# A change to a kernel

A Trainium2 kernel in Tile. Each change is traced through the code before it is run; then its result is given, and at the end why.

## The inputs

From the reference program:

~~~python
D_MODEL = 2048
BATCH = 1
SEQ = 256
DEPTH = 1
DEC_BATCH = 8
DEC_SEQ = 4
PAST_LEN = 2048
PAGE_SIZE = 128
HEAD_DIM = 128
HEADS_PER_GROUP = 4
GROUPS = ((128, 1), (512, 4), (2048, 16))
N_GROUPS = 3
N_ATT_HEADS = N_GROUPS * HEADS_PER_GROUP
ATT_WIDTH = N_ATT_HEADS * HEAD_DIM
ATT_OUT = HEADS_PER_GROUP * HEAD_DIM
BAND = 128
ATT_SCALE = HEAD_DIM ** -0.5
Q_BLOCK = 128
D_CONV = D_MODEL
CONV_W = 3
D_FF = 5632
LN_EPS = 1e-5
ALPHA = (2.0 * DEPTH) ** 0.25
BETA = (8.0 * DEPTH) ** -0.25
kernel_name = 'hybrid_shortconv_dilated_swa_convffn_step'
_drawn_inputs = setup_inputs
def setup_inputs(seed: int = 0) -> dict:
    key = jax.random.key(seed)
    ks = jax.random.split(key, 24)
    f32 = jnp.float32
    def nrm(k, shape, scale):
        return jax.random.normal(k, shape, f32) * scale
    col_scale = jnp.concatenate([jnp.full((sz,), sc, f32) for sz, sc in
                                 zip(_proj_sizes(), (BETA, 1.0, 1.0, 1.0, 1.0, BETA, 1.0, 1.0))])
    w_in = nrm(ks[0], (D_MODEL, sum(_proj_sizes())), D_MODEL ** -0.5) * col_scale
    kv_shape = lambda win: (DEC_BATCH, min(win, PAST_LEN), 2, HEADS_PER_GROUP, HEAD_DIM)
    return {
        'x_prompt': nrm(ks[1], (BATCH, SEQ, D_MODEL), 1.0),
        'x_sample': nrm(ks[2], (DEC_BATCH, DEC_SEQ, D_MODEL), 1.0),
        'state_conv_mix': nrm(ks[3], (DEC_BATCH, CONV_W - 1, D_CONV), 1.0),
        'cache_kv0': nrm(ks[4], kv_shape(GROUPS[0][0]), 1.0),
        'cache_kv1': nrm(ks[5], kv_shape(GROUPS[1][0]), 1.0),
        'cache_kv2': nrm(ks[6], kv_shape(GROUPS[2][0]), 1.0),
        'state_conv_ffn': nrm(ks[7], (DEC_BATCH, CONV_W - 1, D_FF), 1.0),
        'w_in': w_in,
        'w_conv_mix': nrm(ks[8], (CONV_W, D_CONV), CONV_W ** -0.5),
        'w_branch_a': nrm(ks[9], (D_CONV, D_MODEL), BETA * D_CONV ** -0.5),
        'w_branch_b': nrm(ks[10], (ATT_OUT, D_MODEL), BETA * ATT_OUT ** -0.5),
        'w_out': nrm(ks[11], (D_MODEL, D_MODEL), BETA * D_MODEL ** -0.5),
        'ln1_g': 1.0 + nrm(ks[12], (D_MODEL,), 0.02),
        'ln1_b': nrm(ks[13], (D_MODEL,), 0.02),
        'w_up': nrm(ks[14], (D_MODEL, 2 * D_FF), BETA * D_MODEL ** -0.5),
        'w_conv_ffn': nrm(ks[15], (CONV_W, D_FF), CONV_W ** -0.5),
        'w_down': nrm(ks[16], (D_FF, D_MODEL), BETA * D_FF ** -0.5),
        'ln2_g': 1.0 + nrm(ks[17], (D_MODEL,), 0.02),
        'ln2_b': nrm(ks[18], (D_MODEL,), 0.02),
    }
def setup_inputs(seed=0):
    import zlib
    import numpy as np
    out = dict(_drawn_inputs(seed))
    spreads = {}
    factors = {'ln1_g': 7.991, 'ln1_b': 7.592, 'ln2_g': 8.015, 'ln2_b': 8.047}
    for name, (base, spread) in spreads.items():
        noise = np.random.default_rng([zlib.crc32(name.encode()), seed]).standard_normal(out[name].shape)
        drawn = base * np.exp(spread * noise) if base else spread * noise
        out[name] = __import__('jax').numpy.asarray(drawn.astype(out[name].dtype))
    for name, factor in factors.items():
        out[name] = (out[name] * factor).astype(out[name].dtype)
    return out
~~~

## The kernel

This version passes the check below. Parts that the changes do not touch are left out, as marked.

~~~python
import math
from contextlib import ExitStack
import numpy as np
import concourse.bass as bass
import concourse.tile as tile
from concourse import mybir
from concourse._compat import with_exitstack
F32 = mybir.dt.float32
F32R = mybir.dt.float32r
AF = mybir.ActivationFunctionType
ALU = mybir.AluOpType
AX = mybir.AxisListType
PSUM = bass.MemoryType.PSUM
P = 128
D = 2048
KD = D // P
SEQ = 256
NB, NT = 8, 4
NS = NB * NT
T = SEQ + NS
H = T // 2
HG = H + 1
HX = 2 * HG + 2
FF = 5632
KF = FF // P
HK = KD // 2
THIRDS = (8, 16, 8, 12)
NG, NH = 3, 4
DIL = (1, 4, 16)
BAND = 128
SCALE = P**-0.5
EPS = 1e-5
ALPHA = 2.0**0.25
UW = SEQ + 2 + NB * (NT + 2)
YW = UW - 2
BIG = 1e30
SW = NG * P + NG * NS
NC = 4
NI = SEQ // NC
NW = P // NC
NQ = P // 32
N_NEW = NT + NG - 1
MB = 1 + 2 + 2
SLOPE = [[float(np.float32(2.0 ** (-8.0 * (g * NH + j + 1) / (NG * NH)))) for j in range(NH)] for g in range(NG)]
C_ID = 0
C_SB = C_ID + P
C_BM = C_SB + SW
C_TM = C_BM + NB * NS
C_M0 = C_TM + NT
C_M1 = C_M0 + NG * P
C_W = C_M1 + NG * 2 * P
R_WCM = 0
R_WCF = R_WCM + KD * 3
R_LN = R_WCF + KF * 3
R_SM = R_LN + 4 * KD
R_SF = R_SM + KD * 2 * NB
R_W = R_SF + KF * 2 * NB
NB_QKV = 3 * NG * NH
N_CT = 18
N_REST = 48
N_PIECE = 2
N_WARM = 16
PACE = 12, 13
LATER = 3
N_MOVES = 7
N_MOVES_TWO = 9
N_LATE = 3
N_PAUSE = 5
SUM_R = 0, 1, 2, 3
SUM_ALL = 15, 4, 5, 6, 7, 12, 13, 14
AHEAD = 5
PLAIN = range(8, 12)
PLAIN_DVE = 8
OUT_ORDER = (0, 1), (1, 1), (8, 1), (2, 1), (3, 1), (9, 1), (15, 1), (4, 2), (10, 1), (6, 2), (12, 2), (14, 1), (11, 1)
N_FILL = 6
TWO = slice(0, H), slice(H, T)
MEAN_HI, MEAN_LO, DEV_HI, DEV_LO = range(0, P, 32)
@with_exitstack
def layer_kernel(ctx: ExitStack, tc: tile.TileContext, ins, outs):
    nc = tc.nc
    pe, dve, act, pool, sp = nc.tensor, nc.vector, nc.scalar, nc.gpsimd, nc.sync
    big = ctx.enter_context(tc.tile_pool(name="big", bufs=1))
    wp = ctx.enter_context(tc.tile_pool(name="wp", bufs=3))
    wk = ctx.enter_context(tc.tile_pool(name="wk", bufs=2))
    ps = ctx.enter_context(tc.tile_pool(name="ps", bufs=5, space=PSUM))
    uid = [0]
    def nm(s):
        uid[0] += 1
        return f"{s}_{uid[0]}"
    def sb(pl, shape, tag, dt=F32, bufs=None):
        return pl.tile(shape, dt, tag=tag, name=nm(tag), bufs=bufs)
    def acc(half=H):
        return sb(ps, [P, half, 2], "acc")
    def h2(ap):
        return ap.rearrange("p (h a) -> p h a", h=2)
    def h3(ap):
        return ap.rearrange("p k (h a) -> p k h a", h=2)
    def t2(ap):
        return ap.rearrange("p (a h) -> p h a", h=2)
    def att(cols=512):
        return sb(ps, [P, cols], "att", bufs=2)
    def f32(ap):
        return ap.bitcast(F32)
    loads = [0]
    w_load = [None]
    steps_on, pause = [False], [0]
    no_sync = mybir.DependencyInfo(mybir.DependencyClass.NoSync, mybir.DependencyReason.DATA)
    def behind(i, after):
        tc.add_manual_dep(i.ins, after.ins.name, no_sync, reason="pace")
    copies = [(outs["o_rest"][n], ins["rest"][n]) for n in range(N_REST)]
    copies += [(outs["o_" + c][n], ins[c][n]) for n in range(N_CT) for c in ("ck", "cv")]
    def copy_rest(after):
        if copies:
            behind(sp.dma_start(*copies.pop()), after)
    w_split = []
    def half_block(st, k0, n):
        hi = sb(wp, [P, HK, P], "whi", F32R, bufs=4)
        lo = sb(wp, [P, HK, P], "wlo", F32R, bufs=4)
        w_split[:] = split(hi[:, :n, :], lo[:, :n, :], st[:, k0 : k0 + n, :])
        return hi, lo, n
    def weight_list():
# ... lines 122 to 138 left out
    def prepare():
        src, nk = next(w_left, (None, 0))
        if nk == 0:
            return
        st = sb(wp, [P, KD, P], "wst")
        src = src.rearrange("p (k c) -> p k c", c=P)
        loads[0] += 1
        for k0 in range(0, nk, HK if loads[0] == 1 else nk):
            k = slice(k0, k0 + (HK if loads[0] == 1 else nk))
            d = sp.dma_start(st[:, k, :], src[:, k])
        n = loads[0]
        w_load[0] = d
        if n >= 20 and n % 10 in (0, 3, 7):
            copy_rest(d)
        w_ready.append([half_block(st, k0, min(HK, nk - k0)) for k0 in range(0, nk, HK)])
    last_mm = [None]
    prompt = [None, 0]
    soon = []
    all_heads = [False]
    n_moves = [N_MOVES]
    def some_moves(n):
        for _ in range(n):
            if soon:
                soon.pop(0)()
    def prompt_step():
        some_moves(N_LATE if all_heads[0] else n_moves[0])
        if prompt[0]:
            prompt[1] -= 1
            if prompt[1] <= 0:
                prompt[1] = next(prompt[0], None)
                if prompt[1] is None:
                    prompt[0] = None
    def product(x):
        w = w_ready.pop(0)
        if not w_ready:
            prepare()
        if pause[0]:
            pause[0] -= 1
        elif steps_on[0]:
            next(steps, None)
        o = acc(x[0].shape[-1])
        mms(o, w, x)
        prompt_step()
        return o.rearrange("p a h -> p h a")
    def mms(out, w, x):
        nk = sum(n for _, _, n in w)
        k = 0
        for hi, lo, n in w:
            for c in range(n):
                xh_k, xl_k = (t[:, k].rearrange("p h a -> p a h") for t in x)
                pe.matmul(out, hi[:, c, :], xh_k, start=k == 0, stop=False)
                pe.matmul(out, hi[:, c, :], xl_k, start=False, stop=False)
                last_mm[0] = pe.matmul(out, lo[:, c, :], xh_k, start=False, stop=k == nk - 1)
                k += 1
    def split(hi, lo, src):
        return act.copy(hi, src), dve.tensor_tensor(lo, src, f32(hi), ALU.subtract)
# ... lines 195 to 198 left out
    o = sb(ps, [P, T], "acc")
    for _ in range(N_WARM):
# ... lines 201 to 213 left out
    for k0 in range(0, KD, N_PIECE):
# ... lines 215 to 223 left out
    for k0 in range(0, KD, N_PIECE):
        k = slice(k0, k0 + N_PIECE)
        h = slice(k0 % HK, k0 % HK + N_PIECE)
        parts = (
            (xh[:, k, :, :H], xl[:, k, :, :H], xs[:, k].rearrange("p k (a h) -> p k h a", h=2)),
            (w_two_hi[:, :, k], w_two_lo[k0 // HK][:, :, h], w_two[:, :, k]),
            (w_one_hi[k0 // HK][:, h], w_one_lo[k0 // HK][:, h], w_one[:, k]),
        )
# ... lines 232 to 242 left out
        for before, i in zip(row, row[1:]):
# ... lines 244 to 249 left out
        def first_w(lo, b, k):
            if b < 2:
                return w_two_lo[k // HK][:, b, k % HK] if lo else w_two_hi[:, b, k]
            return (w_one_lo if lo else w_one_hi)[k // HK][:, k % HK]
        before = None
        for k0 in range(0, KD, N_PIECE):
# ... lines 256 to 271 left out
    def pa_take(n):
        pa_at[0] += n
        return pa[:, pa_at[0] - n : pa_at[0]]
# ... lines 275 to 286 left out
    def in_q(at, n):
        return xs_flat[:, at : at + n * P].rearrange("p (b k) -> p b k", k=P)
# ... lines 289 to 314 left out
    def in_a_row(row):
        for before, i in zip(row, row[1:]):
            behind(i, before)
    def turned(out, src, n_in=P, n_out=P):
        for b in range(0, n_in, 32):
            for a in range(0, n_out, 32):
                behind(dve.transpose(out[b : b + 32, :, a : a + 32], src[a : a + 32, :, b : b + 32]), w_split[1])
            yield
    o_next = []
    def far_keys(h, g):
        at = (1 + h) * P + (g - 1) * NI
        return slice(at, at + (1 + h) * NW)
# ... lines 327 to 330 left out
            po = sb(ps, [P, SEQ], "acc")
# ... lines 332 to 347 left out
    def squares(out, src):
        behind(dve.transpose(out, src), w_split[1])
    def move(quadrants, out, src, on_dve=False):
        if len(set(quadrants)) == 1:
            pool.tensor_copy(out, src)
        elif on_dve:
            soon.append(lambda: behind(dve.tensor_copy(out, src), w_split[1]))
        else:
            soon.append(lambda: behind(act.copy(out, src), w_split[0]))
    def moved(out, src, on_dve=False):
        for a in range(0, P, 32):
            for b in range(0, P, 32):
                move((a, b), out[b : b + 32, :, a : a + 32], src[a : a + 32, :, b : b + 32], on_dve)
# ... lines 361 to 366 left out
            second = sb(ps, [P, 512], *(("att", F32, 2), ("long", F32, 1), ("acc",))[n])
# ... lines 368 to 389 left out
    def no_keys():
        pool.memset(s_half[0][:, P:].rearrange("p (g k) -> p g k", g=NG - 1)[:, :, NW:], -BIG)
    def softmax(j, s3):
# ... lines 393 to 402 left out
        for h in range(2):
# ... lines 404 to 408 left out
            dve.tensor_scalar_mul(s[h], s[h], st[:, 3:4])
    def values(vT):
        squares(v_squares[:, :2], vT[:, 0, :SEQ].rearrange("p (b k) -> p b k", b=2))
        for g in range(1, NG):
            squares(
                v_squares[:, 2:, (g - 1) * NI : g * NI].rearrange("p c (h i) -> p c h i", i=32),
                vT[:, g, :SEQ].rearrange("p (h i c) -> p c h i", h=2, c=NC),
            )
    def weights(p):
        some_moves(len(soon))
        squares(s_squares, s_all)
        moved(p, s_squares)
    def early_head(j, vT):
        values(vT)
        moved(v_three[j], v_squares)
        yield 1
# ... lines 425 to 439 left out
    def last_head(head, vT):
        s3 = score_row([head])
        softmax(head[0], s3[0])
        values(vT)
        moved(late_v, v_squares)
        yield 1
        weights(late_p)
        yield 2
        o_next.append((head[0], late_v, late_p))
    dd_all = sb(big, [P, KD * T], "dd")
    kv = dd_all[:, : 2 * 2 * NG * T].rearrange("p (b c g t) -> p b c g t", b=2, c=2, g=NG)
    sw = [dd_all[:, 2 * 2 * NG * T :], sb(wk, [P, (NB + 1) * NH * NS], "sw", bufs=1)]
# ... lines 452 to 455 left out
    halves = [dd_all[:, n : n + n_half] for n in ((MB + 2 + NC) * P, (MB + 2 + NC) * P + n_half)]
    def far_tile(tile, w, sums, b):
        n = NH // 2
        rows = slice(b * NT, (b + 1) * NT)
        for h in range(2):
            j = slice(h * n, (h + 1) * n)
            t = tile[:, h * n_half : (h + 1) * n_half]
            yield t, t, w[:, j, rows], sums[:, j, :, rows].rearrange("p j q t -> p j t q")
    def near_tile(tile, w, sums, t, b0):
        n = NB // 4
        for h in range(2):
            b = slice(b0 + h * n, b0 + (h + 1) * n)
            yield (
                halves[h], tile[:, h * n_half : (h + 1) * n_half],
                w.rearrange("p j (b t) -> p t b j", t=NT)[:, t, b],
                sums.rearrange("p j q (b t) -> p t b j q", t=NT)[:, t, b],
            )
    def weighted(part, on_act):
        out, t, w, _ = part
        n = w.shape[1], w.shape[2], P
        o, t = (a.rearrange("p (a b c) -> p a b c", a=n[0], b=n[1]) for a in (out, t))
        if on_act:
            for a in range(n[0]):
                for b in range(n[1]):
                    behind(act.activation(o[:, a, b], t[:, a, b], AF.Copy, scale=w[:, a, b : b + 1]), w_split[0])
            return
        behind(pool.tensor_tensor(o, t, w.unsqueeze(3).broadcast_to([P, *n]), ALU.mult), w_split[1])
    def folded(part):
        t, _, _, out = part
        behind(dve.tensor_reduce(
            out, t.rearrange("p (a b q c) -> p a b q c", a=out.shape[1], b=out.shape[2], c=32), AX.X, ALU.add,
            apply_transpose=True,
        ), w_split[1])
    def in_quadrants(out, src, same=None):
# ... lines 490 to 520 left out
        def by_row(t):
            return t.rearrange("p (j r) -> p j r", j=NH)
# ... lines 523 to 525 left out
        def key_spread(g):
            n_g = 1 if g == 0 else NG - 1
            src = (sw[1] if g == 0 else sw[0])[:, : n_g * n_sum].rearrange("p (g j q r) -> p g j q r", g=n_g, j=NH, q=NQ)
            out = key_parts[:, :, g : g + n_g].rearrange("p a g (j r) -> p a g j r", j=NH)
            in_quadrants(lambda to, a: out[to, a], lambda at, q: src[at, :, :, q])
        def key_sum():
            behind(
                dve.tensor_reduce(
                    by_key.rearrange("p (g r) -> p g r", g=NG), key_parts.rearrange("p a g r -> p g r a"),
                    AX.X, ALU.add,
                ), w_split[1],
            )
        def new_products(first, n):
            for k in range(first, first + n):
                g = max(0, k - NT + 1)
                o, q, new = at_new[:, k - first], q_s[:, g], k_s[:, g]
                if g == 0:
                    o, q, new = (t.rearrange("p j (b t) -> p j b t", t=NT) for t in (o, q, new))
                    new = new[:, :, :, k : k + 1].broadcast_to([P, NH, NB, NT])
                behind(pool.tensor_tensor(o, q, new, ALU.mult), w_split[1])
        def new_fold(first, n):
            behind(dve.tensor_reduce(
                by_class[:, first : first + n].rearrange("p k j -> p (k j)"),
                at_new[:, :n].rearrange("p k j r -> p (k j) r"), AX.X, ALU.add, apply_transpose=True,
            ), w_split[1])
        def new_spread():
            in_quadrants(
                lambda to, a: new_parts[to, a], lambda at, j: by_class[at, :, j],
            )
        def last_output():
            some_moves(len(soon))
            all_heads[0] = True
            row = output_row()
            in_a_row([last_mm[0]] + row)
        def by_fours(blocks):
            todo = blocks()
            return lambda: next(todo, None)
        def scores_by_row():
            yield from turned(*(t[:, : NG * P].rearrange("p (g k) -> p g k", g=NG) for t in (s, by_key)))
# ... lines 565 to 577 left out
        def weights_by_key():
            blocks = sw[1][:, : NG * P].rearrange("p (g k) -> p g k", k=P)
            for b in range(0, P, 32):
                yield from turned(sT[b : b + 32], blocks[:, :, b : b + 32], 32)
        def weights_over():
            yield from turned(w_over, w_new.unsqueeze(2).broadcast_to([P, N_NEW, P]))
        def new_keys():
            for k in range(N_NEW):
                if k < NT:
                    w = w_over[:, k].rearrange("p (j b t) -> p j b t", j=NH, t=NT)
                    v = v_s[:, :, 0].rearrange("p j (b t) -> p j b t", t=NT)[:, :, :, k : k + 1].broadcast_to(
                        [P, NH, NB, NT]
                    )
                else:
                    w, v = by_row(w_over[:, k]), v_s[:, :, 1 + k - NT]
                behind(pool.tensor_tensor(w, w, v, ALU.mult), w_split[1])
        def new_sum():
            behind(dve.tensor_reduce(o_new, w_over.rearrange("p k r -> p r k"), AX.X, ALU.add), w_split[1])
        def of_all(g):
            a, b = (t.rearrange("p j q r -> p (j q r)") for t in (sums_v[0], sums_v[g]))
            behind((dve if g == NG - 1 else pool).tensor_tensor(a, a, b, ALU.add), w_split[1])
        def spread():
            in_quadrants(
                lambda to, a: by_row(o_parts[to, a]), lambda at, q: sums_v[0][at, :, q], lambda to: by_row(o_new[to])
            )
        def output():
            behind(dve.tensor_reduce(o_s, o_parts.rearrange("p a r -> p r a"), AX.X, ALU.add), w_split[1])
            split(*(h3(t)[:, :, :, P:] for t in (ybh, ybl)), o_s.rearrange("p (j a h) -> p j h a", j=NH, h=2))
        todo = {}
        def at(n, what, *args):
            todo.setdefault(n, []).append((what, args))
        tiles = {}
        def load(which, n):
            tiles[which, n] = t = sb(wk, [P, 2048], "cache", bufs=3)
            behind(sp.dma_start(t, ins[which][n]), w_load[0])
        parts = {}
        def multiply(u, h, which, n, t):
            w, sums = (q_s, sums_k) if which == "ck" else (sT.rearrange("p g (j r) -> p g j r", j=NH), sums_v)
            if h:
                pass
            elif n < 2:
                parts[u] = list(near_tile(tiles[which, n], w[:, 0], sums[0], t, n * NB // 2))
            else:
                g, b = 1 + (n - 2) // NB, (n - 2) % NB
                parts[u] = list(far_tile(tiles[which, n], w[:, g], sums[g], b))
            weighted(parts[u][h], h == 1)
        def fold(u, h):
            folded(parts[u][h])
# ... lines 626 to 709 left out
    def conv_in(u, state):
        pool.memset(u[:, 0:2], 0.0)
        tail = u[:, SEQ + 2 :].rearrange("p (b r) -> p b r", b=NB)
        pool.tensor_copy(tail[:, :, 0:2], prm[:, state : state + 2 * NB].rearrange("p (b r) -> p b r", b=NB))
        return u[:, 2 : SEQ + 2], tail[:, :, 2:]
    def conv(u, w0):
        y = sb(wk, [P, YW], "cy", bufs=2)
        act.activation(y, u[:, :YW], AF.Copy, scale=prm[:, w0 : w0 + 1])
        for i in (1, 2):
            dve.scalar_tensor_tensor(y, u[:, i : i + YW], prm[:, w0 + i : w0 + i + 1], y, ALU.mult, ALU.add)
        return y
    def of_tokens(p, s):
        return t2(p), s.rearrange("p b (r h) -> p h b r", h=2)
    def of_halves(t):
        return t[:, :, :P], t[:, :, P:].rearrange("p h (b r) -> p h b r", b=NB)
    def last_rows(dst, u):
        pool.tensor_copy(dst[:, 0:2], u[:, SEQ : SEQ + 2])
        return pool.tensor_copy(
            dst[:, 2:].rearrange("p (b r) -> p b r", b=NB),
            u[:, SEQ + 2 :].rearrange("p (b r) -> p b r", b=NB)[:, :, NT:],
        )
    def gated(out, y, o, add=None):
        yt = y[:, SEQ : SEQ + NB * (NT + 2)].rearrange("p (b r) -> p b r", b=NB)
        for a, b, c in zip(of_halves(h2(out)), of_tokens(y[:, :SEQ], yt[:, :, 2:]), of_halves(o)):
            if add is None:
                dve.tensor_tensor(a, b, c, ALU.mult)
            elif len(a.shape) == 3:
                dve.scalar_tensor_tensor(a, c, add, b, ALU.add, ALU.mult)
            else:
                for h in range(2):
                    dve.scalar_tensor_tensor(a[:, h], c[:, h], add, b[:, h], ALU.add, ALU.mult)
# ... lines 741 to 766 left out
    for _ in steps:
# ... lines 768 to 771 left out
    for i in range(KD):
        pg = product(x)
        sg = sb(wk, [P, T], "h", bufs=2)
        act.activation(h2(sg), pg, AF.Sigmoid)
        o = product((h3(ybh), h3(ybl)))
        m = sb(wk, [P, T], "ya", bufs=2)
        dve.tensor_tensor(h2(m), h2(sg), o, ALU.mult)
        pool.tensor_tensor(m, m, ma[:, i], ALU.add)
        split(mxh[:, i], mxl[:, i], m)
    dd = sb(big, [P, KD, T], "dd")
    lw = sb(wk, [P, 7, T], "cache", bufs=3)
    def by_token(out, src):
        dve.tensor_reduce(out, src.rearrange("p (k c) -> p k c", c=32), AX.X, ALU.add, apply_transpose=True)
    def over_partitions(out, src):
        dve.transpose(
            out.rearrange("p (k c) -> p k c", c=32), src.unsqueeze(2).broadcast_to([P, src.shape[1], 32])
        )
    class Norm:
        def __init__(self, g, b, tail):
            self.g, self.b, self.tail = g, b, tail
            self.s1, self.s2, self.c = (lw[:, k] for k in range(3))
        def first(self, d):
            n = T // 32
            sums, own, p = lw[:, 3, :n], lw[:, 4, :n], lw[:, 5]
            by_token(sums, d)
            for q in range(NQ):
                act.activation(own[q * 32 : (q + 1) * 32], sums[:32], AF.Copy, scale=1.0 / 32)
            over_partitions(p, own)
            act.copy(h2(self.c) if self.tail else self.c, t2(p) if self.tail else p)
            dve.tensor_tensor(d, d, p, ALU.subtract)
        def add(self, i, d):
            last = i == KD - 1
            q = self.s2 if i == 0 else sb(wk, [P, T], "cy", bufs=2)
            for at in TWO if last and self.tail else (slice(0, T),):
                act.activation(q[:, at], d[:, at], AF.Square)
            i_sum = None
            if i == 0:
                i_sum = pool.tensor_copy(self.s1, d)
            elif not last or not self.tail:
                pool.tensor_tensor(self.s1, self.s1, d, ALU.add)
                i_sum = pool.tensor_tensor(self.s2, self.s2, q, ALU.add)
            if i == KD - 2:
                act.activation(lw[:, 3, 0:1], q[:, 0:1], AF.Abs_reciprocal_sqrt)
            if i == KD - 2 and self.tail:
                self.w = w = sb(big, [P, 4, T], "ybl", F32R)
                split(w[:, 0:2], w[:, 2:4], lw[:, 0:2])
            if last and not self.tail:
                n = 2 * T // 32
                sums, total = lw[:, 3, :n], lw[:, 5, :n]
                parts = lw[:, 4, : NQ * n].rearrange("p (a k) -> p a k", a=NQ)
                both = lw[:, 0:2].rearrange("p s t -> p (s t)")
                by_token(sums, both)
                in_quadrants(lambda to, a: parts[to, a], lambda at, q: sums[at])
                dve.tensor_reduce(total, parts.rearrange("p a k -> p k a"), AX.X, ALU.add)
                dve.tensor_scalar_mul(total, total, 1.0 / D)
                over_partitions(both, total)
                self.p1, self.p2 = self.s1, self.s2
            elif last:
                self.p1 = att(T)
                self.p2 = att(T), sb(ps, [P, T], "long", bufs=1)
                row = [last_mm[0]]
                for k in range(0, 4, 2):
                    row.append(pe.matmul(self.p1, ones_d, self.w[:, k], start=k == 0, stop=False))
                for o, at in zip(self.p2, TWO):
                    for k in range(1, 4, 2):
                        row.append(pe.matmul(o[:, :H], ones_d, self.w[:, k, at], start=k == 1, stop=False))
                row.append(pe.matmul(self.p1, f32(ones_d), d, start=False, stop=True))
                for o, at in zip(self.p2, TWO):
                    row.append(pe.matmul(o[:, :H], f32(ones_d), q[:, at], start=False, stop=True))
                in_a_row(row)
                last_mm[0] = row[-1]
            return i_sum
        def at(self, c, i):
            return prm[:, c + i : c + i + 1]
        def finish(self):
            mu, v, r, t = (lw[:, k] for k in range(3, 7))
            act.copy(mu, self.p1)
            act.activation(t, self.p1, AF.Square)
            dve.scalar_tensor_tensor(v, self.p2, EPS, t, ALU.add, ALU.subtract)
            act.activation(r, v, AF.Abs_reciprocal_sqrt)
            dve.tensor_tensor(t, r, r, ALU.mult)
            dve.scalar_tensor_tensor(t, t, -0.5, v, ALU.mult, ALU.mult)
            dve.scalar_tensor_tensor(r, t, 1.5, r, ALU.add, ALU.mult)
            dve.scalar_tensor_tensor(mu, mu, -1.0, r, ALU.mult, ALU.mult)
            self.r, self.nmr = r, mu
        def factors(self, w):
            g, b = (prm[:, c : c + KD] for c in (self.g, self.b))
            n = KD // 4
            for i in range(0, KD, n):
                k = slice(i, i + n)
                f = sb(wk, [P, n, P], "sw", F32R, bufs=1)
                pool.memset(f32(f), 0.0)
                act.activation(f[:, :, MEAN_HI], g[:, k], AF.Copy, scale=-1.0)
                act.activation(f[:, :, MEAN_LO], g[:, k], AF.Copy, scale=-1.0)
                dve.scalar_tensor_tensor(
                    f[:, :, MEAN_HI + 1], g[:, k], -1.0, f32(f[:, :, MEAN_HI]), ALU.mult, ALU.subtract
                )
                act.copy(f[:, :, DEV_HI], b[:, k])
                act.copy(f[:, :, DEV_LO], b[:, k])
                dve.tensor_tensor(f[:, :, DEV_HI + 1], b[:, k], f32(f[:, :, DEV_HI]), ALU.subtract)
                yield
                p = att(n * P).rearrange("p (k c) -> p k c", k=n)
                for _ in turned(p, f32(f)):
                    pass
                yield
                act.copy(w[:, k], p)
        def prepare(self, i, d, hi, lo):
            return act.activation(hi, d, AF.Copy, scale=self.at(self.g, i)), dve.scalar_tensor_tensor(
                lo, d, self.at(self.g, i), f32(hi), ALU.mult, ALU.subtract
            )
        def finish_out(self, dh, dl, d_plain, w, rows, d_last, g_last, y, out):
            mu, t, r = (lw[:, k] for k in range(2, 5))
            mean = self.p1
            halves = [(at, o[:, :H], o[:, H:]) for at, o in zip(TWO, self.p2)]
            in_act = [act.activation(t[:, at], mean[:, at], AF.Square) for at in TWO]
            def lower(at, src):
                return dve.tensor_tensor(rows[at : at + 32], src[at : at + 32], f32(rows[at : at + 32]), ALU.subtract)
            in_act.append(act.copy(rows[: MEAN_LO + 32], mean[: MEAN_LO + 32]))
            in_dve = [
                dve.scalar_tensor_tensor(v, v, EPS, t[:, at], ALU.add, ALU.subtract) for at, v, _ in halves
            ]
            in_dve.append(lower(MEAN_LO, mean))
            in_act += [act.activation(r0, v, AF.Abs_reciprocal_sqrt) for _, v, r0 in halves]
            in_act += [act.activation(t[:, at], r0, AF.Square) for at, _, r0 in halves]
            in_act.append(act.copy(mu, mean))
            in_dve += [
                dve.scalar_tensor_tensor(t[:, at], t[:, at], -0.5, v, ALU.mult, ALU.mult) for at, v, _ in halves
            ]
            in_dve += [
                dve.scalar_tensor_tensor(r[:, at], t[:, at], 1.5, r0, ALU.add, ALU.mult) for at, _, r0 in halves
            ]
            in_pe = [last_mm[0]]
            idle = sb(ps, [P, T], "acc")
            def fill(n):
                in_pe.extend(pe.matmul(idle, ident_r, dh[:, 0], start=True, stop=True) for _ in range(n))
            def parts(i):
                o = sb(ps, [P, T], "acc")
                if i == KD - 1:
                    in_pe.append(pe.matmul(o, g_last, d_last, start=True, stop=False))
                else:
                    in_pe.append(pe.matmul(o, ident_r, dh[:, i], start=True, stop=False))
                    in_pe.append(pe.matmul(o, ident_r, dl[:, i], start=False, stop=False))
                return o
            def product_r(i, o):
                in_dve.append(dve.tensor_tensor(y[:, i], o, r, ALU.mult))
            in_pool = []
            def on_pool(i, b, op):
                k = d_plain[:, i - PLAIN[0]]
                in_pool.append(pool.tensor_tensor(k, k, b, op))
            for i in PLAIN:
                on_pool(i, mu, ALU.subtract)
                on_pool(i, r, ALU.mult)
            def plain_on_dve(i):
                in_dve.append(dve.tensor_scalar(
                    y[:, i], d_plain[:, i - PLAIN[0]], self.at(self.g, i), self.at(self.b, i), ALU.mult, ALU.add
                ))
            early = [(i, parts(i)) for i in SUM_R]
            in_pe += [pe.matmul(o, w[:, i], rows, start=False, stop=True) for i, o in early]
            fill(N_FILL)
            dev = mean
            for n, (i, o) in enumerate(early):
                if n == 2:
                    in_dve += [dve.tensor_tensor(dev[:, at], v, r[:, at], ALU.mult) for at, v, _ in halves]
                    i_dev = act.copy(rows[DEV_HI:], dev[DEV_HI:])
                product_r(i, o)
                if n == 2:
                    plain_on_dve(PLAIN_DVE)
            in_dve.append(lower(DEV_LO, dev))
            def complete(i, o):
                in_pe.append(pe.matmul(o, w[:, i], rows, start=False, stop=True))
                product_r(i, o)
            late = [(i, parts(i)) for i in SUM_ALL[:AHEAD]]
            for o in late[: AHEAD - 1]:
                complete(*o)
            for n, i in enumerate(SUM_ALL[AHEAD:], AHEAD - 1):
                late.append((i, parts(i)))
                complete(*late[n])
            complete(*late[-1])
            for k0, n in OUT_ORDER:
                for i in range(k0, k0 + n):
                    if i in SUM_R:
                        in_act.append(act.activation(y[:, i], y[:, i], AF.Identity, bias=self.at(self.b, i)))
                        if i == SUM_R[1]:
                            in_act.append(i_dev)
                    elif i in PLAIN and i != PLAIN_DVE:
                        in_act.append(act.activation(
                            y[:, i], d_plain[:, i - PLAIN[0]], AF.Identity, bias=self.at(self.b, i),
                            scale=self.at(self.g, i),
                        ))
                sp.dma_start(out[:, k0 : k0 + n, :], y[:, k0 : k0 + n, :])
            for row in (in_act, in_dve, in_pool, in_pe):
                in_a_row(row)
    n1 = Norm(R_LN, R_LN + KD, False)
    for i in range(KD):
        o = product((h3(mxh), h3(mxl)))
        xf = sb(wk, [P, T], "h", bufs=2)
        pool.tensor_tensor(h2(xf), f32(x[0][:, i]), f32(x[1][:, i]), ALU.add)
        if i == 0:
            dve.scalar_tensor_tensor(h2(dd[:, i]), h2(xf), ALPHA, o, ALU.mult, ALU.add)
            n1.first(dd[:, i])
            for c in range(2):
                split(xh[:, :, c, H], xl[:, :, c, H], prm[:, R_LN + c * KD : R_LN + (c + 1) * KD])
        else:
            dve.scalar_tensor_tensor(xf, xf, ALPHA, n1.c, ALU.mult, ALU.subtract)
            dve.tensor_tensor(h2(dd[:, i]), h2(xf), o, ALU.add)
        act.activation(x[0][:, i], h2(dd[:, i]), AF.Copy, scale=n1.at(n1.g, i))
        dve.scalar_tensor_tensor(
            x[1][:, i], h2(dd[:, i]), n1.at(n1.g, i), f32(x[0][:, i]), ALU.mult, ALU.subtract
        )
        n1.add(i, dd[:, i])
    n1.finish()
    def normed(o):
        w = sb(wk, [P, 2], "wgb", bufs=2)
        act.copy(w, o[:, :, H])
        t = sb(wk, [P, T], "h", bufs=2)
        dve.tensor_tensor(h2(t), o[:, :, :H], h2(n1.r), ALU.mult)
        dve.scalar_tensor_tensor(t, n1.nmr, w[:, 0:1], t, ALU.mult, ALU.add)
        return h2(t), w[:, 1:2]
    cf = sb(big, [P, KF, 2 + 2 * NB], "qk_s")
    f = 0
    n2 = Norm(R_LN + 2 * KD, R_LN + 3 * KD, True)
    n2_w = sb(wk, [P, KD, P], "cache", F32R, bufs=3)
    factors = n2.factors(n2_w)
    ident_r = sb(big, [P, P], "v_s", F32R)
    act.copy(ident_r, ident)
    sums = []
    for part, nf in enumerate(THIRDS):
        gh = sb(big, [P, KD, T], "yah", F32R)
        gl = sb(big, [P, KD, T], "yal", F32R)
        for k in range(nf):
            pa = product(x_gb if part == 0 else x)
            u = sb(wk, [P, UW + 2], "u", bufs=2)
            up, us = conv_in(u[:, :UW], R_SF + f * 2 * NB)
            if part == 0:
                pa, b1 = normed(pa)
                for a, b in zip(of_tokens(up, us), of_halves(pa)):
                    act.activation(a, b, AF.Identity, bias=b1)
            else:
                for a, b in zip(of_tokens(up, us), of_halves(pa)):
                    act.copy(a, b)
            i_rows = last_rows(cf[:, f], u[:, :UW])
            y = conv(u, R_WCF + f * 3)
            act.activation(y, y, AF.Silu)
            pb = product(x_gb if part == 0 else x)
            gf = sb(wk, [P, T], "ya", bufs=2)
            if part == 0:
                gated(gf, y, *normed(pb))
            else:
                gated(gf, y, pb)
            last_split = split(gh[:, k], gl[:, k], gf)
            f += 1
            if part == 1:
                next(factors, None)
            if part == 0:
                for i in range(k * KD // nf, (k + 1) * KD // nf):
                    with tc.issue_after(i_rows.ins):
                        pool.tensor_tensor(dd[:, i], dd[:, i], n1.r, ALU.mult)
                        pool.tensor_tensor(dd[:, i], dd[:, i], n1.nmr, ALU.add)
                    act.activation(dd[:, i], dd[:, i], AF.Identity, bias=n1.at(n1.b, i), scale=n1.at(n1.g, i))
        if f == KF:
            sp.dma_start(outs["o_cf"].rearrange("p (k r) -> p k r", k=KF), cf)
        if f == KF:
            dh, dl = (sb(big, [P, KD, T], n, F32R) for n in ("xh", "xl"))
            n2_rows = sb(big, [P, T], "ybh", F32R)
            pool.memset(f32(n2_rows[DEV_HI:]), 0.0)
            g_last = sb(wk, [P, P], "ya", bufs=2)
            act.activation(g_last, ident, AF.Copy, scale=n2.at(n2.g, KD - 1))
            d_plain = sb(wk, [P, len(PLAIN), T], "sw", bufs=1)
        for i in range(KD):
            o = product((h3(gh), h3(gl)))
            if part == 0:
                for i_x, *before in zip(split(x[0][:, i], x[1][:, i], h2(dd[:, i])), last_split, w_split):
                    for b in before:
                        behind(i_x, b)
                dve.scalar_tensor_tensor(h2(dd[:, i]), h2(dd[:, i]), ALPHA, o, ALU.mult, ALU.add)
            elif f < KF:
                dve.tensor_tensor(h2(dd[:, i]), h2(dd[:, i]), o, ALU.add)
            else:
                if i > 0:
                    i_c = pool.tensor_tensor(dd[:, i], dd[:, i], n2.c, ALU.subtract)
                    if i > 2:
                        behind(i_c, sums[i - 3])
                by_sum = i not in PLAIN
                d = sb(wk, [P, T], "h", bufs=2) if by_sum else d_plain[:, i - PLAIN[0]]
                for a in (slice(0, H // 2), slice(H // 2, H)) if i == KD - 1 else (slice(0, H),):
                    dve.tensor_tensor(
                        d.rearrange("p (a h) -> p a h", h=2)[:, a], dd[:, i].rearrange("p (h a) -> p a h", h=2)[:, a],
                        o.rearrange("p h a -> p a h")[:, a], ALU.add,
                    )
                if i == 0:
                    n2.first(d)
                sums.append(n2.add(i, d))
                if by_sum and i < KD - 1:
                    n2.prepare(i, d, dh[:, i], dl[:, i])
    yf = sb(big, [P, KD, T], "yah")
    y_out = outs["o_y"].rearrange("p (k t) -> p k t", k=KD)
    n2.finish_out(dh, dl, d_plain, n2_w, n2_rows, d, g_last, yf, y_out)
def _constants():
    c = np.zeros((P, C_W), np.float32)
    c[:, C_ID : C_ID + P] = np.eye(P)
    for g in range(NG):
        for qb, base in ((0, C_M0), (1, C_M1)):
            nk = P * (qb + 1)
            dist = qb * P + np.arange(P)[:, None] - np.arange(nk)[None, :]
            ok = (dist >= 0) & (dist % DIL[g] == 0) & (dist <= BAND * DIL[g])
            c[:, base + g * nk : base + (g + 1) * nk] = np.where(ok, dist, BIG)
    slopes = np.array(SLOPE, np.float64)
    row = np.arange(P)
    rj, rb, rt = row // NS, row % NS // NT, row % NT
    for g in range(NG):
        i = np.arange(P)
        if g == 0:
            dist = P + rt[:, None] - i[None, :]
            ok = dist <= BAND
        else:
            dist = np.broadcast_to(DIL[g] * (P - i)[None, :], (P, P))
            ok = np.ones((P, P), bool)
        v = -slopes[g][rj][:, None] * dist / SCALE
        c[:, C_SB + g * P : C_SB + (g + 1) * P] = np.where(ok, v, -BIG)
        kb, kt = np.arange(NS) // NT, np.arange(NS) % NT
        dist = rt[:, None] - kt[None, :]
        ok = (rb[:, None] == kb[None, :]) & ((dist >= 0) if g == 0 else (dist == 0))
        v = -slopes[g][rj][:, None] * dist * DIL[g] / SCALE
        c[:, C_SB + NG * P + g * NS : C_SB + NG * P + (g + 1) * NS] = np.where(ok, v, -BIG)
    bm = (np.arange(NB)[:, None] == (np.arange(NS) // NT)[None, :]).astype(np.float32)
    c[:, C_BM : C_BM + NB * NS] = bm.reshape(1, -1)
    c[:, C_TM : C_TM + NT] = rt[:, None] == np.arange(NT)[None, :]
    return c
def _blocks(w, order=None):
    k, n = w.shape
    b = w.reshape(k // P, P, n // P, P).transpose(2, 1, 0, 3)
    if order is not None:
        b = b[order]
    return np.ascontiguousarray(b).reshape(-1, P, k)
def _by_feature(a, k):
    a = a.reshape(-1, k, P)
    return a.transpose(2, 1, 0).reshape(P, -1)
def _shapes():
    return {
        "o_y": (P, KD * T),
        "o_k": (NH, P, NG * T),
        "o_v": (NH, P, NG * T),
        "o_cm": (P, KD * (2 + 2 * NB)),
        "o_cf": (P, KF * (2 + 2 * NB)),
        "o_ck": (N_CT, P, 2048),
        "o_cv": (N_CT, P, 2048),
        "o_rest": (N_REST, P, 2048),
    }
def _lay_out(i):
    a = {k: np.asarray(v) for k, v in i.items()}
    x = np.concatenate([a["x_prompt"].reshape(SEQ, D), a["x_sample"].reshape(NS, D)])
    nd, na = KD, NG * NH
    q0, k0, v0, ga, gb = 3 * nd, 3 * nd + na, 3 * nd + 2 * na, 3 * nd + 3 * na, 4 * nd + 3 * na
    order = []
    for j in range(NH):
        for g in range(NG):
            order += [q0 + g * NH + j]
    for j in range(NH):
        for g in range(NG):
            order += [o + g * NH + j for o in (k0, v0)]
    for n in range(nd):
        order += [n, 2 * nd + n, nd + n]
    order += [ga + n for n in range(nd)] + [gb + n for n in range(nd)]
    up = []
    for n in range(KF):
        up += [n, KF + n]
    wd, k0 = [], 0
    for nf in THIRDS:
        w = a["w_down"][k0 * P : (k0 + nf) * P].reshape(nf, P, KD, P)
        wd.append(w.transpose(2, 1, 0, 3).reshape(KD, P, nf * P))
        k0 += nf
    c0 = a["cache_kv0"].reshape(2, 4, P, 2, NH, P)
    c1 = a["cache_kv1"].reshape(NB, P, 4, 2, NH, P)
# ... lines 1145 to 1172 left out
def _collect(r):
    y = r["o_y"].reshape(P, KD, T).transpose(2, 1, 0).reshape(T, D)
    def rows(o, k):
        o = o.reshape(P, k, 2 + 2 * NB).transpose(2, 1, 0).reshape(2 + 2 * NB, k * P)
        return o[:2].reshape(1, 2, k * P), o[2:].reshape(NB, 2, k * P)
    cm_p, cm_s = rows(r["o_cm"], KD)
    cf_p, cf_s = rows(r["o_cf"], KF)
    kv = np.stack([r[n].reshape(NH, P, NG, T).transpose(2, 3, 0, 1) for n in ("o_k", "o_v")], axis=2)
# ... lines 1181 to 1189 left out
    def old(n):
        k = ck[n : n + NB].reshape(NB, P, NH, 4, P).transpose(0, 4, 3, 2, 1)
        v = cv[n : n + NB].reshape(NB, P, NH, 4, P).transpose(0, 1, 3, 2, 4)
        return np.stack([k, v], axis=3)
# ... lines 1194 to 1212 left out
def kernel(**inputs):
# ... lines 1214 to 1217 left out
    for name, a in _lay_out(inputs).items():
        a = np.ascontiguousarray(a)
        arrays[f"in_{name}"] = a
        ins[name] = nc.dram_tensor(f"in_{name}", a.shape, F32, kind="ExternalInput").ap()
    for name, shape in _shapes().items():
        outs[name] = nc.dram_tensor(f"out_{name}", shape, F32, kind="ExternalOutput").ap()
# ... lines 1224 to 1229 left out
~~~

## The check

Each version is built for the chip and then run in the instruction-level simulator with its race detector on. The run must end, and the outputs must be finite and agree with the reference within bounds. A version can fail by a data race, a semaphore race, a deadlock, NaN or inf, wrong values, a read of memory that it has not written, or a refusal by the build. The simulator fills memory that was never written with NaN and refuses most reads of bytes that still belong to an earlier tile. Tile gives a tile its slot at its first write; tiles of one tag take their slots in the order in which the code first writes them, while other ready work may be reordered; a deadlock over slots is found when the kernel is built.

## Change 1, to the kernel above

~~~diff
--- before.py
+++ after.py
@@ -66,13 +66,13 @@
 N_MOVES_TWO = 9
 N_LATE = 3
 N_PAUSE = 5
-SUM_R = 0, 1, 2, 3
-SUM_ALL = 15, 4, 5, 6, 7, 12, 13, 14
-AHEAD = 5
-PLAIN = range(8, 12)
-PLAIN_DVE = 8
-OUT_ORDER = (0, 1), (1, 1), (8, 1), (2, 1), (3, 1), (9, 1), (15, 1), (4, 2), (10, 1), (6, 2), (12, 2), (14, 1), (11, 1)
-N_FILL = 6
+POOL_R = 8, 9
+DVE_R = 0, 1, 2, 3
+POOL_ALL = 10, 11, 12
+DVE_ALL = 4, 5, 6, 7, 13, 14, 15
+LATE = 4, 10, 5, 11, 6, 7, 12, 13, 14, 15
+BEGIN = {5: 13, 6: 14}
+OUT_ORDER = (0, 1), (1, 1), (8, 1), (4, 1), (5, 2), (2, 1), (7, 1), (9, 3), (12, 4), (3, 1)
 TWO = slice(0, H), slice(H, T)
 MEAN_HI, MEAN_LO, DEV_HI, DEV_LO = range(0, P, 32)
 @with_exitstack
@@ -879,8 +879,8 @@
             return act.activation(hi, d, AF.Copy, scale=self.at(self.g, i)), dve.scalar_tensor_tensor(
                 lo, d, self.at(self.g, i), f32(hi), ALU.mult, ALU.subtract
             )
-        def finish_out(self, dh, dl, d_plain, w, rows, d_last, g_last, y, out):
-            mu, t, r = (lw[:, k] for k in range(2, 5))
+        def finish_out(self, dh, dl, w, rows, d_last, g_last, y, out):
+            dev, t, r, v = (lw[:, k] for k in range(2, 6))
             mean = self.p1
             halves = [(at, o[:, :H], o[:, H:]) for at, o in zip(TWO, self.p2)]
             in_act = [act.activation(t[:, at], mean[:, at], AF.Square) for at in TWO]
@@ -888,76 +888,64 @@
                 return dve.tensor_tensor(rows[at : at + 32], src[at : at + 32], f32(rows[at : at + 32]), ALU.subtract)
             in_act.append(act.copy(rows[: MEAN_LO + 32], mean[: MEAN_LO + 32]))
             in_dve = [
-                dve.scalar_tensor_tensor(v, v, EPS, t[:, at], ALU.add, ALU.subtract) for at, v, _ in halves
+                dve.scalar_tensor_tensor(v[:, at], s, EPS, t[:, at], ALU.add, ALU.subtract) for at, s, _ in halves
             ]
             in_dve.append(lower(MEAN_LO, mean))
-            in_act += [act.activation(r0, v, AF.Abs_reciprocal_sqrt) for _, v, r0 in halves]
+            in_act += [act.activation(r0, v[:, at], AF.Abs_reciprocal_sqrt) for at, _, r0 in halves]
             in_act += [act.activation(t[:, at], r0, AF.Square) for at, _, r0 in halves]
-            in_act.append(act.copy(mu, mean))
             in_dve += [
-                dve.scalar_tensor_tensor(t[:, at], t[:, at], -0.5, v, ALU.mult, ALU.mult) for at, v, _ in halves
+                dve.scalar_tensor_tensor(t[:, at], t[:, at], -0.5, v[:, at], ALU.mult, ALU.mult) for at in TWO
             ]
             in_dve += [
                 dve.scalar_tensor_tensor(r[:, at], t[:, at], 1.5, r0, ALU.add, ALU.mult) for at, _, r0 in halves
             ]
+            in_pool = [pool.tensor_tensor(dev, v, r, ALU.mult)]
             in_pe = [last_mm[0]]
-            idle = sb(ps, [P, T], "acc")
-            def fill(n):
-                in_pe.extend(pe.matmul(idle, ident_r, dh[:, 0], start=True, stop=True) for _ in range(n))
-            def parts(i):
-                o = sb(ps, [P, T], "acc")
+            sums = {}
+            def parts(i, *home):
+                sums[i] = o = sb(ps, [P, T], *(home or ("acc",)))
                 if i == KD - 1:
                     in_pe.append(pe.matmul(o, g_last, d_last, start=True, stop=False))
                 else:
                     in_pe.append(pe.matmul(o, ident_r, dh[:, i], start=True, stop=False))
                     in_pe.append(pe.matmul(o, ident_r, dl[:, i], start=False, stop=False))
-                return o
-            def product_r(i, o):
-                in_dve.append(dve.tensor_tensor(y[:, i], o, r, ALU.mult))
-            in_pool = []
-            def on_pool(i, b, op):
-                k = d_plain[:, i - PLAIN[0]]
-                in_pool.append(pool.tensor_tensor(k, k, b, op))
-            for i in PLAIN:
-                on_pool(i, mu, ALU.subtract)
-                on_pool(i, r, ALU.mult)
-            def plain_on_dve(i):
-                in_dve.append(dve.tensor_scalar(
-                    y[:, i], d_plain[:, i - PLAIN[0]], self.at(self.g, i), self.at(self.b, i), ALU.mult, ALU.add
-                ))
-            early = [(i, parts(i)) for i in SUM_R]
-            in_pe += [pe.matmul(o, w[:, i], rows, start=False, stop=True) for i, o in early]
-            fill(N_FILL)
-            dev = mean
-            for n, (i, o) in enumerate(early):
-                if n == 2:
-                    in_dve += [dve.tensor_tensor(dev[:, at], v, r[:, at], ALU.mult) for at, v, _ in halves]
-                    i_dev = act.copy(rows[DEV_HI:], dev[DEV_HI:])
-                product_r(i, o)
-                if n == 2:
-                    plain_on_dve(PLAIN_DVE)
+            def by_rows(i):
+                in_pe.append(pe.matmul(sums[i], w[:, i], rows, start=False, stop=True))
+            def bias(i):
+                in_act.append(act.activation(y[:, i], y[:, i], AF.Identity, bias=self.at(self.b, i)))
+            def times_r(i):
+                if i in POOL_R + POOL_ALL:
+                    in_act.append(act.copy(y[:, i], sums[i]))
+                    in_pool.append(pool.tensor_tensor(y[:, i], y[:, i], r, ALU.mult))
+                else:
+                    in_dve.append(dve.tensor_tensor(y[:, i], sums[i], r, ALU.mult))
+            for i in POOL_R + DVE_R[:3]:
+                parts(i)
+            for i in POOL_R + DVE_R[:3]:
+                by_rows(i)
+            parts(KD - 1, "att", F32, 2)
+            parts(DVE_R[3])
+            by_rows(DVE_R[3])
+            for i in POOL_R + DVE_R:
+                times_r(i)
+            homes = {10: ("att", F32, 2), 5: ("long", F32, 1)}
+            for i in LATE:
+                if i not in (*BEGIN.values(), KD - 1):
+                    parts(i, *homes.get(i, ()))
+            bias(DVE_R[0])
+            in_act.append(act.copy(rows[DEV_HI:], dev[DEV_HI:]))
             in_dve.append(lower(DEV_LO, dev))
-            def complete(i, o):
-                in_pe.append(pe.matmul(o, w[:, i], rows, start=False, stop=True))
-                product_r(i, o)
-            late = [(i, parts(i)) for i in SUM_ALL[:AHEAD]]
-            for o in late[: AHEAD - 1]:
-                complete(*o)
-            for n, i in enumerate(SUM_ALL[AHEAD:], AHEAD - 1):
-                late.append((i, parts(i)))
-                complete(*late[n])
-            complete(*late[-1])
+            bias(DVE_R[1])
+            bias(POOL_R[0])
+            for i in LATE:
+                by_rows(i)
+                times_r(i)
+                if i in POOL_ALL[1:]:
+                    bias((DVE_R[2], POOL_R[1])[POOL_ALL.index(i) - 1])
+                if i in BEGIN:
+                    parts(BEGIN[i])
+            bias(DVE_R[3])
             for k0, n in OUT_ORDER:
-                for i in range(k0, k0 + n):
-                    if i in SUM_R:
-                        in_act.append(act.activation(y[:, i], y[:, i], AF.Identity, bias=self.at(self.b, i)))
-                        if i == SUM_R[1]:
-                            in_act.append(i_dev)
-                    elif i in PLAIN and i != PLAIN_DVE:
-                        in_act.append(act.activation(
-                            y[:, i], d_plain[:, i - PLAIN[0]], AF.Identity, bias=self.at(self.b, i),
-                            scale=self.at(self.g, i),
-                        ))
                 sp.dma_start(out[:, k0 : k0 + n, :], y[:, k0 : k0 + n, :])
             for row in (in_act, in_dve, in_pool, in_pe):
                 in_a_row(row)
@@ -1036,7 +1024,6 @@
             pool.memset(f32(n2_rows[DEV_HI:]), 0.0)
             g_last = sb(wk, [P, P], "ya", bufs=2)
             act.activation(g_last, ident, AF.Copy, scale=n2.at(n2.g, KD - 1))
-            d_plain = sb(wk, [P, len(PLAIN), T], "sw", bufs=1)
         for i in range(KD):
             o = product((h3(gh), h3(gl)))
             if part == 0:
@@ -1051,8 +1038,7 @@
                     i_c = pool.tensor_tensor(dd[:, i], dd[:, i], n2.c, ALU.subtract)
                     if i > 2:
                         behind(i_c, sums[i - 3])
-                by_sum = i not in PLAIN
-                d = sb(wk, [P, T], "h", bufs=2) if by_sum else d_plain[:, i - PLAIN[0]]
+                d = sb(wk, [P, T], "h", bufs=2)
                 for a in (slice(0, H // 2), slice(H // 2, H)) if i == KD - 1 else (slice(0, H),):
                     dve.tensor_tensor(
                         d.rearrange("p (a h) -> p a h", h=2)[:, a], dd[:, i].rearrange("p (h a) -> p a h", h=2)[:, a],
@@ -1061,11 +1047,11 @@
                 if i == 0:
                     n2.first(d)
                 sums.append(n2.add(i, d))
-                if by_sum and i < KD - 1:
+                if i < KD - 1:
                     n2.prepare(i, d, dh[:, i], dl[:, i])
     yf = sb(big, [P, KD, T], "yah")
     y_out = outs["o_y"].rearrange("p (k t) -> p k t", k=KD)
-    n2.finish_out(dh, dl, d_plain, n2_w, n2_rows, d, g_last, yf, y_out)
+    n2.finish_out(dh, dl, n2_w, n2_rows, d, g_last, yf, y_out)
 def _constants():
     c = np.zeros((P, C_W), np.float32)
     c[:, C_ID : C_ID + P] = np.eye(P)
~~~

### Trace

1. Hunks in order.
 - Constants: `SUM_R`, `SUM_ALL`, `AHEAD`, `PLAIN`, `PLAIN_DVE` and `N_FILL` go. `POOL_R`, `DVE_R`, `POOL_ALL`, `DVE_ALL`, `LATE`, `BEGIN` and a new `OUT_ORDER` come.
 - `finish_out` head: loses `d_plain`; `lw` rows 2 to 5 become `dev, t, r, v`.
 - Statistics: the variance moves from PSUM to `v` in SBUF, the `mu` copy goes, and `dev` is made on `pool`.
 - Sums: all 16 blocks use PSUM sums, in tag "acc" (5) plus "att" (2) and "long" (1). Blocks 8 to 12 go through `act.copy` and a `pool` multiply.
 - Output loop: biases move ahead of it, so only DMAs remain.
 - Main loop: the `d_plain` tile in "sw" goes, every `d` is in "h", and `prepare` runs for every i < 15.

2. Names and coverage. Is a removed name still used? In the printed lines `PLAIN`, `d_plain`, `SUM_R` and `fill` all vanish together, and the call `n2.finish_out(dh, dl, n2_w, n2_rows, d, g_last, yf, y_out)` fits the new signature. `POOL_R + DVE_R + LATE` gives 8,9,0,1,2,3 and 4,10,5,11,6,7,12,13,14,15, each block once. `OUT_ORDER` gives 0,1,8,4,5-6,2,7,9-11,12-15,3: sixteen blocks, none twice. `sums = {}` is local to `finish_out` and does not disturb the list of the same name outside.

3. Main loop. Are `dh` and `dl` written for blocks 8 to 11? `if i < KD - 1: n2.prepare(...)` now writes blocks 0 to 14, and block 15 is read as `d_last` with `g_last`. The `d` of blocks 8 to 11, now in "h", is freed by the square, the `s1` add and the two `prepare` instructions, exactly the readers a block such as 5 already had. No reader of an older `d` depends on a newer one, so two slots suffice. `n2_w` is filled by `factors` for all 16 blocks.

4. `lw` rows. Row 2 was `n2.c`, last read by the `pool` subtraction at i = 15, and the write of `dev` comes after it as a tracked WAR. Row 5 was `p` in `first`, read there at i = 0. Row 3 held scratch. `v[:, at]` is written in both halves, 0:144 and 144:288, by `dve.scalar_tensor_tensor(v[:, at], s, EPS, ...)` before `in_pool = [pool.tensor_tensor(dev, v, r, ALU.mult)]` reads all 288, and `r` is likewise filled in both halves. No byte is read unwritten.

5. Operand rules. GpSimd cannot touch PSUM, the Trainium skill's PSUM page says. The `pool` operands are `dev`, `v`, `r` and `y[:, i]`, all SBUF. The PSUM source of blocks 8 to 12 is read by `act.copy(y[:, i], sums[i])`. Each DVE instruction has one PSUM input at most: `s` with `t`, `mean` with `rows`, `r0` with `t`, `sums[i]` with `r`. `lower(DEV_LO, dev)` takes `dev[96:128]` and `rows[96:128]`, both SBUF in one quadrant. A sum is 288 × 4 = 1152 bytes, inside one bank.

6. PSUM slots, "acc". First writes run 8,9,0,1,2,3,4,11,6,7,12,13,14. The first five fill the five slots. Block 3 needs one of these five slots, likely that of 8, whose reader `act.copy(y[:, 8], sums[8])` is written later in the code than `parts(DVE_R[3])`. Is that a cycle? The act chain ahead of that copy is two squares, the copy to `rows`, two reciprocal roots and two squares; none needs `parts(3)`. The copy also needs `by_rows(8)`, which precedes `parts(3)` in `in_pe`, and the "yah" slot, freed by the last products. So the release can run while the PE waits: no cycle.

7. Middle and last trips. 4 waits for copy 9; 11, 6 and 7 wait for `times_r` of 0, 1 and 2; 12 waits for `times_r(3)`. Those multiplies stand in `in_dve` before `lower(DEV_LO, dev)` and need only `r` and earlier PE work. 13 starts after `by_rows(5)` and needs block 4's slot, freed by its DVE multiply, whose `by_rows(4)` is earlier. 14 starts after `by_rows(6)` and can take block 11's slot, freed by `act.copy(y[:, 11], ...)`, whose `by_rows(11)` is earlier. Every edge points back along the PE row.

8. "att" and "long". `p1` and `p2[0]` hold the two "att" slots, `p2[1]` holds "long". Block 15 takes an "att" slot once the statistics' readers finish: for `p1` the squares, the copy to `rows` and `lower(MEAN_LO, mean)`. Block 10 needs `p2[0]` free and 5 needs `p2[1]`; their last reader is the `r` multiply-add in `in_dve`, before any `times_r`. With `mu` gone and `dev` in SBUF, no late reader holds `p1`. Closed by `dev, t, r, v = (lw[:, k] for k in range(2, 6))`.

9. The `rows` hazard. Early sums 8,9,0,1,2,3 must see zeros in `rows[DEV_HI:]`. Can the copy of `dev` overtake? `act.copy(rows[DEV_HI:], dev[DEV_HI:])` is traced after `by_rows(3)`, so the WAR orders it. It needs `by_rows(3)`, which needs copy 8, earlier in `in_act`. `bias(0)` just ahead needs `times_r(0)`, which depends on nothing later. `lower(DEV_LO, dev)` follows it, and `by_rows(4)` reads both as RAW.

10. Cross-engine chains. `in_act` then has bias 1, bias 8, copies 10, 11, bias 2, copy 12, bias 9, bias 3. Bias 8 waits for the pool multiply of 8, which waits for `dev` and copy 8, both earlier. Bias 9 waits on pool's third instruction. Pool's 10, 11 and 12 wait only for their act copies. No loop appears.

11. Values. An early block gives r·(g·d − g·mean) and then bias b. A late block adds b·dev with dev = v·r, and v·r·r is 1 after the Newton step. Early blocks 0,1,2,3,8,9 each receive one `bias`: 0, 1, 8, then 2 at 11, 9 at 12, 3 at the end. Late blocks receive none. In each sum the first matmul has `start=True` and `by_rows` has `stop=True`, with one group per bank, so no flag clears another group. Output DMAs follow all writes of `y` in the trace.

12. Weighing. No fault follows from the printed lines. The riskiest new access is block 3's sum in the slot of block 8, whose releasing read is written later; `act.copy(y[:, i], sums[i])`, placed in `in_act` before anything that needs `by_rows(3)`, closes it. What remains is chance over slot scheduling. The forecast is a pass.

Verdict before the run: it passes the check (chance of passing: 86 in 100).

### Result

The version passed the check. It also gave the right result on a Trainium2 chip.

## Why change 1 passed

A near version deadlocked:

~~~text
DeadlockException: Deadlock detected!
Tile acc_2259_20432 (needed by I-20433, InstMatmult from kernel.py::910) is waiting for a slot of tag 'acc' of pool 'ps' (bufs=5); all of that tag's slots are held by acc_2254_20407, acc_2255_20410, acc_2256_20413, acc_2257_20416, acc_2258_20426.
If the tiles on a line above must be live at the same time, raise bufs= for their tag or give some of them another tag.
  line 1210, in kernel: with tile.TileContext(nc, schedule_with_timeline_sim=True) as tc:
~~~

From that version to this one:

~~~diff
--- before.py
+++ after.py
@@ -72,5 +72,5 @@
 DVE_ALL = 4, 5, 6, 7, 13, 14, 15
 LATE = 4, 10, 5, 11, 6, 7, 12, 13, 14, 15
-BEGUN = 7
+BEGIN = {5: 13, 6: 14}
 OUT_ORDER = (0, 1), (1, 1), (8, 1), (4, 1), (5, 2), (2, 1), (7, 1), (9, 3), (12, 4), (3, 1)
 TWO = slice(0, H), slice(H, T)
@@ -930,7 +930,7 @@
                 times_r(i)
             homes = {10: ("att", F32, 2), 5: ("long", F32, 1)}
-            late = [i for i in LATE if i != KD - 1]
-            for i in late[:BEGUN]:
-                parts(i, *homes.get(i, ()))
+            for i in LATE:
+                if i not in (*BEGIN.values(), KD - 1):
+                    parts(i, *homes.get(i, ()))
             bias(DVE_R[0])
             in_act.append(act.copy(rows[DEV_HI:], dev[DEV_HI:]))
@@ -938,11 +938,11 @@
             bias(DVE_R[1])
             bias(POOL_R[0])
-            for n, i in enumerate(LATE):
+            for i in LATE:
                 by_rows(i)
                 times_r(i)
                 if i in POOL_ALL[1:]:
                     bias((DVE_R[2], POOL_R[1])[POOL_ALL.index(i) - 1])
-                if n + BEGUN < len(late):
-                    parts(late[n + BEGUN])
+                if i in BEGIN:
+                    parts(BEGIN[i])
             bias(DVE_R[3])
             for k0, n in OUT_ORDER:
~~~

The place where it could most easily have broken is the start of blocks 13 and 14 in tag "acc", which has five slots.

After the first loop over `LATE`, 4, 11, 6, 7 and 12 hold them; 10 and 5 live in "att" and "long". A slot comes free only when `by_rows` and the reader in `times_r` have run, and `in_a_row` keeps `in_pe` in written order. `BEGIN = {5: 13, 6: 14}` starts 13 after `by_rows(5)`, when 4 can already be released, and 14 after `by_rows(6)`, when 11 can be.

The near version began the same seven blocks, since `late[:BEGUN]` is 4, 10, 5, 11, 6, 7, 12. But `parts(late[n + BEGUN])` started 13 after `by_rows(4)` and 14 after `by_rows(10)`. Block 13 could take 4's slot. Block 14 then found 11, 6, 7, 12 and 13 holding all five, and their `by_rows` stood behind it in the PE row: a cycle.

The message fits: `acc_2259_20432` waits and five tiles hold. They are likely 14, against 11, 6, 7, 12 (`acc_2254_20407` to `acc_2257_20416`) and 13 (`acc_2258_20426`). The rule, that a slot's release must not depend on work behind the waiting write, rests on the code and the message.

The trace in hindsight. Step 7 decided it: it has 13 start after `by_rows(5)` in block 4's slot and 14 after `by_rows(6)` in block 11's slot, with the freeing reads earlier in the rows. That is what the near version lacked for block 14. Step 12 names block 3's sum as the riskiest access; it closes by the line given there, while the near version's run points to block 14, already closed in step 7. The slot sequence, the sixteen blocks and 288 × 4 = 1152 bytes recount correctly. The pass settles the doubt over slot scheduling; the chip run, with the right result, is its own evidence. No deciding step rested on left-out lines.

To carry over. When sums started early share a fixed number of PSUM slots and the PE order is pinned, list for each new start the slot it needs, and check that the matmul finishing that slot's old sum comes before the start in the PE row and that its reader waits for nothing behind the start.
